# A change to a kernel

A Trainium2 kernel in raw Bass. Each change is traced through the code before it is run; then its result is given, and at the end why.

## The inputs

From the reference program:

~~~python
D_MODEL = 1024
BATCH = 1
SEQ = 256
DEPTH = 2
HEAD_DIM = 64
N_SB_HEADS = 12
SB_WIDTH = N_SB_HEADS * HEAD_DIM
N_MEM_HEADS = 4
MEM_WIDTH = N_MEM_HEADS * HEAD_DIM
MEM_TOKENS = 256
MIX_WIDTH = SB_WIDTH + MEM_WIDTH
POOL_WINDOWS = (2, 4, 8, 16)
N_POOL_GROUPS = len(POOL_WINDOWS)
POOL_WIDTH = SB_WIDTH
POOL_GROUP = POOL_WIDTH // N_POOL_GROUPS
D_FF = -(-8 * D_MODEL // (3 * 256)) * 256
SB_BLOCK = 128
N_A_LAYERS = DEPTH // 2
N_B_LAYERS = DEPTH - N_A_LAYERS
EPS = 1e-6
DEPTH_2 = 1
N_HEADS_A = 8
N_IDX_HEADS = 8
IDX_DIM = 32
TOPK_TOKENS = 256
N_HEADS_B = 8
N_KV_GROUPS_B = 2
HEADS_PER_GROUP = N_HEADS_B // N_KV_GROUPS_B
CMP_BLOCK = 32
CMP_STRIDE = 16
CMP_HIDDEN = 128
SLC_BLOCK = 64
N_SLC_BLOCKS = 16
WINDOW = 512
FORCED_SCORE = 1.0e4
N_BUCKETS = 32
MAX_DISTANCE = 128
D_FF_2 = 4 * D_MODEL
Q_BLOCK_A = 128
Q_BLOCK_B = 64
W_QA = N_HEADS_A * HEAD_DIM
W_KA = HEAD_DIM
W_VA = HEAD_DIM
W_QI = N_IDX_HEADS * IDX_DIM
W_KI = IDX_DIM
W_WI = N_IDX_HEADS
def setup_inputs(seed=0):
    out = dict(first_inputs(seed))
    for name, value in second_inputs(seed + 1).items():
        if name != "x":
            out[name + "_2"] = value
    return out
def setup_inputs(seed=0):
    import zlib
    import numpy as np
    out = dict(_drawn_inputs(seed))
    spreads = {}
    factors = {'mem_norm': 8.0,
     'kv_norm': 2.841,
     'b_norm_mix': 4.897,
     'norm_mix_2': 3.283,
     'cmp_pe_k_2': 8.0,
     'cmp_pe_v_2': 3.078,
     'norm_mlp_2': 3.141,
     'norm_final_2': 2.727}
    for name, (base, spread) in spreads.items():
        noise = np.random.default_rng([zlib.crc32(name.encode()), seed]).standard_normal(out[name].shape)
        drawn = base * np.exp(spread * noise) if base else spread * noise
        out[name] = __import__('jax').numpy.asarray(drawn.astype(out[name].dtype))
    for name, factor in factors.items():
        out[name] = (out[name] * factor).astype(out[name].dtype)
    return out
~~~

## The kernel

This version passes the check below. Parts that the changes do not touch are left out, as marked.

~~~python
import math
from contextlib import ExitStack
import numpy as np
import concourse.bass as bass
from concourse import mybir
S = 256
D = 1024
P = 128
KC = D // P
FF1 = 2816
FF2 = 4096
SB = 768
# ... lines 13 to 23 left out
C_QA, C_KA, C_VA, C_QI, C_KI, C_WI, C_QB, C_KVB, C_GB = 0, 512, 576, 640, 896, 928, 936, 1448, 2216
# ... lines 25 to 32 left out
U0, G0, EMPTIED_BY, PAIR = {}, {}, [], []
# ... lines 34 to 49 left out
def emptied(g, engine):
    return EMPTIED_BY[:g + 1].count(engine)
# ... lines 52 to 61 left out
def build(nc, A):
    fp32, f32r, i32 = mybir.dt.float32, mybir.dt.float32r, mybir.dt.int32
    ACT, ALU, AX = mybir.ActivationFunctionType, mybir.AluOpType, mybir.AxisListType
    ctx = ExitStack()
    with ctx:
# ... lines 67 to 100 left out
        pc = place("pc", 512)
# ... lines 102 to 142 left out
        strip = over("strip", 16 * 384)
# ... lines 144 to 146 left out
        ps = ctx.enter_context(nc.psum_tensor("ps", [P, 8, 512], fp32))
# ... lines 148 to 152 left out
        s_gact, s_gdve = sem("groups_emptied_act"), sem("groups_emptied_dve")
# ... lines 154 to 166 left out
        s_qk, s_qkc = sem("qk_transposed"), sem("qk_copied")
        s_lg, s_m, s_e, s_p = sem("logits"), sem("row_max"), sem("exps"), sem("probs")
# ... lines 169 to 176 left out
        s_x2p, s_x2h, s_x2, s_gel, s_cmpp, s_cmpc = (sem(n) for n in ("cmp_tokens", "cmp_hi", "cmp_lo",
            "cmp_gelu", "cmp_kv", "cmp_kv_copied"))
        s_clr = sem("cmp_logits_read")
        s_uarg, s_tanh = sem("gelu_arg"), sem("gelu_tanh")
        s_clg, s_clm, s_cex, s_cp, s_cpt, s_cptc = (sem(n) for n in ("cmp_logits", "cmp_shifted", "cmp_exps",
# ... lines 182 to 207 left out
        def bank(b, lo=0, hi=512):
            return ps[:, b, lo:hi]
        def both(t, cols, lo, n=512):
# ... lines 211 to 234 left out
        cmx, csum, crec = (tiny[:, 32 + 16 * n:48 + 16 * n] for n in range(3))
# ... lines 236 to 254 left out
        pc_v = pc[:, :].rearrange("p (h n) -> p h n", h=16)[:, :, 0:15]
# ... lines 256 to 278 left out
        def _(sp):
# ... lines 280 to 290 left out
            def load(us, i, src, n=UNIT):
                if not (isinstance(i, int) and us + 4 * i < NRAW):
                    sp.wait_ge(s_mm, 4 * i + us - NRAW + 1)
                sp.dma_start(ring(raw, us)[:, 0:n], src).then_inc(s_raw[us % NRAW], 16)
# ... lines 295 to 341 left out
        def _(pool):
# ... lines 343 to 360 left out
            for n, (rows, part, at) in enumerate(GROUP_PARTS):
                dst, src = (t[rows, :].rearrange("p (z n) -> p z n", z=2)[:, :, lo:lo + 192]
# ... lines 363 to 365 left out
                nc.gpsimd.tensor_copy(dst, src).then_inc(s_gw, 1)
                pool.wait_ge(s_gw, 2 * n + 1)
                nc.gpsimd.tensor_tensor(g_lo[rows, :].rearrange("p (z n) -> p z n", z=2)[:, :, at:at + 192], src,
                                        dst.bitcast(fp32), ALU.subtract).then_inc(s_gw, 1)
# ... lines 370 to 384 left out
            pool.dma_start(strip[:, :].rearrange("p (h c) -> p h c", h=16),
                           bass.AP(A["table"].tensor, 0, [[1, P], [512, 16], [1, 384]])).then_inc(s_strip, 16)
# ... lines 387 to 396 left out
            pool.wait_ge(s_gact, emptied(G0["front"] + 1, "act"))
            copied(X_KC, C_KC + HD, -HD, HD)
            copied(X_VC, C_VC + HD, -HD, HD)
            pool.wait_ge(s_gact, emptied(G0["front"] + 2, "act"))
# ... lines 401 to 403 left out
            pool.wait_ge(s_gact, emptied(G0["front_rest"], "act"))
# ... lines 405 to 418 left out
        def _(act):
# ... lines 420 to 422 left out
            def link(ins):
                chain[0] += 1
                ins.then_inc(s_act, 1)
                act.wait_ge(s_act, chain[0])
# ... lines 427 to 440 left out
            def transposed_hi(k, dsts, banks):
                for r in banks:
                    act.wait_ge(s_tp, 4 * k + r + 1)
                    for j in range(2):
                        for g, hi in dsts:
                            c = 2 * r + j
                            src = bank(4 + r, S * j, S * j + S)
# ... lines 448 to 452 left out
            def enter_norm(norm, prev, set_, dsts, following, rows_first=False, squares_first=False):
# ... lines 454 to 459 left out
                act.wait_ge(s_gdve, emptied(G0[prev], "dve"))
# ... lines 461 to 464 left out
                act.wait_ge(s_gdve, emptied(G0[prev] + 1, "dve"))
# ... lines 466 to 492 left out
            def empty_group(g, view, norm, func=ACT.Copy, hi=512):
# ... lines 494 to 496 left out
                ins.then_inc(s_gact, 1)
# ... lines 498 to 539 left out
            def q_copy(k, dst, b, scale):
                act.wait_ge(s_qk, k)
                A_(dst, bank(b), ACT.Copy, scale=scale).then_inc(s_qkc, 1)
# ... lines 543 to 569 left out
            def corrections(job, counted, bs, b_of):
                if not isinstance(b_of, int) or b_of >= 2:
                    act.wait_ge(s_gdve, emptied(G0[job] - 1, "dve") + b_of - 1)
                A_(slices(slot(mlp_b, bs % 2)), quad_banks(bs % 2, S, 2 * S), ACT.Copy).then_inc(s_cor, 1)
            def gated_act(name, done, norm):
                def body(bs, i, entry=False):
# ... lines 576 to 587 left out
                    A_(h_hi[:, bass.ds(512 * bs + 1024 * i, 512)], slot(mlp_a, bs % 2, 512, 1024), ACT.Copy).then_inc(s_hhi, 1)
# ... lines 589 to 631 left out
            def sb_softplus(p):
                if p == 0:
                    for e in range(2):
                        act.wait_ge(s_abs, e + 1)
                        v = sb_half(sbE, 0, e)
                        link(A_(v, v, ACT.Exp))
# ... lines 638 to 640 left out
                for e in range(2):
# ... lines 642 to 644 left out
                    A_(v, v, ACT.Exp).then_inc(s_act, 1)
# ... lines 646 to 650 left out
            def sb_weights(p):
# ... lines 652 to 654 left out
                A_(sbW[:, 768 * (p % 2):768 * (p % 2) + 768].rearrange("p (z n) -> p z n", z=2),
                   ps[:, SB_BANK[p % 3]:SB_BANK[p % 3] + 2, 0:384], ACT.Exp).then_inc(s_wt, 1)
# ... lines 657 to 688 left out
            act.preload_act_table(ACT.Exp)
# ... lines 690 to 718 left out
            split_hi(U0["front_a"])
# ... lines 720 to 725 left out
            split_hi(U0["front_a"] + 1)
            act.wait_ge(s_gact, emptied(G0["front_rest"], "act"))
            A_(gb.rearrange("p (t n) -> p t n", t=2), both(front, W_FRONT, C_GB, 24), ACT.Exp, scale=-1.0)\
# ... lines 729 to 732 left out
            A_(gth, ga2, ACT.Exp, scale=-2.0).then_inc(s_tanh, 1)
# ... lines 734 to 736 left out
            q_copy(8, ch(TT, 4, 2), 6, HD ** -0.5)
            q_copy(9, ch(TT, 6, 2), 5, HD ** -0.5)
            act.wait_ge(s_cmpp, 1)
            A_(kcmpT, bank(7, 0, 30), ACT.Copy)
            A_(vcmp, bank(7, 128, 256), ACT.Copy).then_inc(s_cmpc, 1)
            split_hi(U0["gates"] + 1)
# ... lines 743 to 750 stand in the diff
                empty_group(G0["gates"] + b, both(gates, 2 * D, 512 * b), "front")
            n, a0 = len(CAUSAL_PAIRS), A0["nsa"]
            for p in range(n + 3):
                if p >= 4 and p % 2 == 0:
                    for end in ends_of(p - 4):
                        pair_hi(end, s_pv, a0 + 2 * p - 4)
                if 2 <= p < n + 2:
                    act.wait_ge(s_pv, a0 + 2 * p - 6)
                    for e in range(2):
                        act.wait_ge(s_pt, a0 + 2 * p - 3 + e)
# ... lines 761 to 763 left out
                if p < n:
                    for e in range(2):
                        a = a0 + 2 * p + e
                        act.wait_ge(s_m, a + 1)
                        for T, (lo, hi) in enumerate(CAUSAL):
                            v = prob_of(p, e, lo, hi)
                            ins = A_(v, v, ACT.Exp, bias=nmax[e][:, T:T + 1], scale=-1.0,
# ... lines 771 to 776 stand in the diff
                    act.wait_ge(s_cpt, 1)
                    A_(pct[:, :], bank(6), ACT.Copy).then_inc(s_cptc, 1)
                if p in GATE_EMPTY:
                    gate_block(GATE_EMPTY[p])
                if p in GATE_SPLIT:
                    split_hi(U0["gates"] + GATE_SPLIT[p])
            act.wait_ge(s_gact, emptied(G0["gates"] + 3, "act"))
# ... lines 784 to 793 left out
            def up2(bs, i, qs=(0, 1)):
# ... lines 795 to 800 left out
                A_(h_hi[:, bass.ds(1024 * bs + 2048 * i, 1024)], slot(mlp_a, bs % 2), ACT.Copy).then_inc(s_hhi, 1)
# ... lines 802 to 831 left out
        def _(dve):
            V = nc.vector
            chain = [0]
            def link(ins):
                chain[0] += 1
                ins.then_inc(s_dve, 1)
                dve.wait_ge(s_dve, chain[0])
            def split_lo(us, i=0, n=UNIT):
                dve.wait_ge(s_hi, us + 1 + 4 * i)
                V.tensor_tensor(ring(w_lo, us)[:, 0:n], ring(raw, us)[:, 0:n],
                                ring(w_hi, us)[:, 0:n].bitcast(fp32), ALU.subtract).then_inc(s_lo, 1)
# ... lines 843 to 848 left out
            def inverse_rms(name, tile=None):
# ... lines 850 to 852 left out
                link(V.scalar_tensor_tensor(v, ssq[:, 0:2][:, at], EPS, ssq[:, 2:4][:, at], ALU.add, ALU.add))
                link(V.tensor_scalar(y.bitcast(i32), v.bitcast(i32), -0.5, float(0x5F3759DF), ALU.mult, ALU.add))
                link(V.scalar_tensor_tensor(g, v, -0.5, y, ALU.mult, ALU.mult))
                for step in range(3):
                    link(V.tensor_tensor(e, g, y, ALU.mult))
                    ins = V.scalar_tensor_tensor(y, e, 1.5, y, ALU.add, ALU.mult)
                    if step < 2:
                        ins.then_inc(s_dve, 1)
                        chain[0] += 1
                        link(V.scalar_tensor_tensor(g, e, 1.5, g, ALU.add, ALU.mult))
                return ins
            def transposed_lo(k, dsts, banks):
                for r in banks:
                    dve.wait_ge(s_nhi, 4 * k + r + 1)
                    for j in range(2):
                        for g, hi, lo in dsts:
                            c = 2 * r + j
                            src, h = bank(4 + r, S * j, S * j + S), ch(hi, c).bitcast(fp32)
                            if g is None:
                                ins = V.tensor_tensor(ch(lo, c), src, h, ALU.subtract)
                            else:
                                ins = V.scalar_tensor_tensor(ch(lo, c), src, gam[:, g + c:g + c + 1], h,
                                                             ALU.mult, ALU.subtract)
# ... lines 876 to 881 left out
            def add_to_x(name, units, nb):
                half_done(name, nb, units)
                if name in ("a_down", "b_down"):
                    for T in range(2):
                        v = tok(x_sb, D, T)[:, 512 * nb:512 * nb + 512]
                        ins = V.scalar_tensor_tensor(v, bank(2 * PAIR[G0[name] + nb] + T), rst[name[0] + "_ffn"][:, T:T + 1], v,
                                                     ALU.mult, ALU.add)
# ... lines 889 to 891 left out
                V.tensor_tensor(v, v, pair_banks(PAIR[G0[name] + nb]), ALU.add).then_inc(s_gdve, 1)
# ... lines 893 to 912 left out
            def pair_lo(end, hi=m_hi, lo=m_lo, his=0):
                o, c = end
                dve.wait_ge(s_ohi, max(o + 1, his))
                V.tensor_tensor(ch(lo, c), out_of(o), ch(hi, c).bitcast(fp32),
                                ALU.subtract).then_inc(s_olo, 1)
# ... lines 918 to 921 left out
            def mem_max(stage, h):
                dve.wait_ge(s_lg, A0[stage] + h + 1)
                V.tensor_reduce(m_max[h], bank(MEM_L[h // 2] + h % 2).rearrange("p (t n) -> p t n", t=2),
                                AX.X, ALU.max, negate=True).then_inc(s_m, 1)
            def mem_norm(stage, h):
                dve.wait_ge(s_e, A0[stage] + h + 1)
                link(V.reciprocal(m_rec[h], m_sum[h]))
# ... lines 929 to 937 left out
            V.memset(pc[:, :], 0.0).then_inc(s_dve, 1)
            chain[0] += 1
            link(V.memset(cw[:, 60:80], 0.0))
            dve.wait_ge(s_idn, 2)
            V.tensor_tensor(stack, ident[0:60, 0:30], ident[0:60, 30:60], ALU.add).then_inc(s_stk, 1)
# ... lines 943 to 950 left out
            def part_lo(n, us=0):
                dve.wait_ge(*((s_hi, us + 1) if n == 3 else (s_inh, 3 * us + n) if us + n else (s_in0, 1)))
                v = slice(UNIT * us + FIRST_PARTS[n], UNIT * us + FIRST_PARTS[n] + 512)
                V.tensor_tensor(w_lo[:, v], raw[:, v], w_hi[:, v].bitcast(fp32), ALU.subtract)\
# ... lines 955 to 985 left out
            dve.wait_ge(s_gdve, emptied(G0["in"] + 1, "dve"))
# ... lines 987 to 1002 left out
            for half in range(2):
                for sums, rows, c0, g in ((SA, slice(0, P), 0, 0), (SA, slice(0, 64), 1, 0),
                                          (SB_, slice(64, P), 1, 1), (SB_, slice(0, P), 2, 1)):
                    c = c0 + 3 * half
                    V.scalar_tensor_tensor(U[rows, c, PAD:], sums[rows, c, PAD:], 1.0 / WINDOWS[g + 2 * half],
                                           U[rows, c, PAD:], ALU.mult, ALU.subtract).then_inc(s_pool, 1)
            def pooled_lo(n):
                dve.wait_ge(s_poolh, n + 1)
                v = slice(3 * S * n, 3 * S * n + 3 * S)
                V.tensor_tensor(pool_lo[:, v].rearrange("p (c n) -> p c n", n=S), U[:, 3 * n:3 * n + 3, PAD:],
                                pool_hi[:, v].rearrange("p (c n) -> p c n", n=S).bitcast(fp32), ALU.subtract)                    .then_inc(s_pooll, 1)
            pooled_lo(0)
            split_lo(U0["mem_b"] + 1)
            def grouped_lo(c):
                dve.wait_ge(s_ghi, c + 1)
                g = 8 * len(GAMMAS) + c
                V.scalar_tensor_tensor(ch(a_lo, c), bank(c % 2, 0, S), gam[:, g:g + 1], ch(a_hi, c).bitcast(fp32),
                                       ALU.mult, ALU.subtract).then_inc(s_glo, 1)
# ... lines 1021 to 1042 left out
            def gated_dve(name, done, norm):
                def body(bs, i, entry=False):
# ... lines 1045 to 1054 left out
                    V.tensor_tensor(slices(t), quad_banks(bs % 2, 0, S), slices(c_), ALU.add).then_inc(s_gdve, 1)
                    dve.wait_ge(s_gdve, emptied(G0[name] - 1, "dve") + b_of + 1)
# ... lines 1057 to 1064 left out
                    cols = bass.ds(512 * bs + 1024 * i, 512)
                    V.tensor_tensor(h_lo[:, cols], h, h_hi[:, cols].bitcast(fp32), ALU.subtract).then_inc(s_hlo, 1)
# ... lines 1067 to 1080 left out
            for c in range(KC):
# ... lines 1082 to 1084 left out
                ins = V.scalar_tensor_tensor(ch(m_lo, c), bank(4 + c // 2, S * (c % 2), S * (c % 2) + S), gam[:, g:g + 1],
                                             ch(m_hi, c).bitcast(fp32), ALU.mult, ALU.subtract)
# ... lines 1087 to 1093 left out
            def queries(nb):
                q = PAIR[G0["q"] + nb]
                V.scalar_tensor_tensor(slices(qTB[:, 1024 * nb:1024 * nb + 1024]), pair_banks(q).rearrange("p b (z n) -> p (b z) n", z=2),
                                       HD ** -0.5, rms_rows.unsqueeze(1).broadcast_to([P, 4, S]), ALU.mult, ALU.mult)\
                    .then_inc(s_gdve, 1)
            dve.wait_ge(s_half, HALF["q"] + 1)
            dve.wait_ge(s_rbq, 1)
            queries(0)
# ... lines 1102 to 1109 left out
            def sb_plus(p, heads=(0, 1)):
                for e in heads:
# ... lines 1112 to 1114 left out
                    V.scalar_tensor_tensor(sb_half(sbL, p, e), bank(SB_BANK[p % 3] + e, 0, 384), 0.0,
                                           sb_half(sbE, p, e), ALU.max, ALU.add).then_inc(s_sbl, 1)
# ... lines 1117 to 1124 left out
            queries(1)
# ... lines 1126 to 1164 left out
            link(inverse_rms("mix2"))
# ... lines 1166 to 1169 left out
            def x2_assemble(n):
                dve.wait_ge(s_x2t, n + 1)
                for par in range(2):
                    for g in range(2):
                        z = S * (g ^ par)
                        src = ps[64 * par:64 * par + 64, 5 + n, z + par:z + par + 1]
                        src = bass.AP(src.tensor, src.offset, [src.ap[0], [2, 16], [16, 15]])
                        pe_ = peT[64 * par:64 * par + 64, 16 * n:16 * n + 1]
                        pe_ = bass.AP(pe_.tensor, pe_.offset, [pe_.ap[0], [1, 16], [0, 15]])
                        dst = pb[64 * par:64 * par + 64, 480 * n:480 * n + 480]\
                            .rearrange("p (j g n) -> p j g n", j=16, g=2)[:, :, g, :]
                        ins = V.tensor_tensor(dst, src, pe_, ALU.add)
                ins.then_inc(s_x2p, 1)
            def x2_lo(n):
                dve.wait_ge(s_x2h, n + 1)
                V.tensor_tensor(x2(n, 1), x2_tokens(n), x2(n, 0).bitcast(fp32), ALU.subtract).then_inc(s_x2, 1)
# ... lines 1186 to 1192 left out
            dve.wait_ge(s_gact, emptied(G0["front"] + 2, "act"))
            V.tensor_scalar(wi.rearrange("p (t n) -> p t n", t=2), both(front, W_FRONT, C_WI, 8), (8 * 32) ** -0.5, None,
                            ALU.mult).then_inc(s_wi, 1)
            split_lo(U0["front_a"])
            def index_sum(h):
                dve.wait_ge(s_rl, h + 1)
                dve.wait_ge(*((s_ac, h) if h else (s_wi, 1)))
                for T, (lo, hi) in enumerate(CAUSAL):
# ... lines 1201 to 1205 left out
                    else:
                        ins = V.scalar_tensor_tensor(s_, r, w, s_, ALU.mult, ALU.add)
# ... lines 1208 to 1212 left out
            split_lo(U0["front_a"] + 1)
            dve.wait_ge(s_gbe, 1)
            link(V.tensor_scalar(gb, gb, -NEG, 1.0, ALU.min, ALU.add))
            V.reciprocal(gb, gb).then_inc(s_gb, 1)
            dve.wait_ge(s_hid, 1)
            link(V.tensor_copy(ga1, bank(7, 0, 60)))
            link(V.tensor_tensor(ga2, ga1, ga1, ALU.mult))
            link(V.tensor_scalar(ga2, ga2, 0.044715, 1.0, ALU.mult, ALU.add))
            link(V.tensor_tensor(ga2, ga2, ga1, ALU.mult))
# ... lines 1222 to 1225 left out
            link(V.tensor_scalar(gth, gth, 1.0, None, ALU.add))
            link(V.reciprocal(gth, gth))
# ... lines 1228 to 1230 left out
            n, a0 = len(CAUSAL_PAIRS), A0["nsa"]
# ... lines 1232 to 1241 left out
                    ins = V.match_replace(sc[:, lo:hi], top8[:, 8 * T:8 * T + 8], sc[:, lo:hi], TAKEN)
                return marked(ins)
            dve.wait_ge(s_strip, 32)
            dve.wait_ge(s_ac, 8)
            for T, (lo, hi) in enumerate(CAUSAL):
                ins = V.tensor_tensor(sc[:, lo:hi], sc[:, lo:hi], caus[:, 256 * T:256 * T + hi - lo], ALU.add)
# ... lines 1248 to 1272 stand in the diff
                link(V.tensor_scalar(csum, csum, 1.0e-30, None, ALU.max))
                link(V.reciprocal(crec, csum))
                dve.wait_ge(s_gb, 1)
                link(V.tensor_tensor(crec.rearrange("p (t n) -> p t n", t=2), crec.rearrange("p (t n) -> p t n", t=2),
                                     gb.rearrange("p (t n) -> p t n", t=2)[:, :, 0:8], ALU.mult))
                V.tensor_tensor(pc_v, pc_v, per_row(crec), ALU.mult).then_inc(s_cp, 1)
            for p in range(n + 3):
                if p >= 4 and p % 2 == 0:
                    ends = ends_of(p - 4)
                    for end in ends:
                        pair_lo(end, his=ends[-1][0] + 1)
                if p < n:
                    u = CAUSAL_PAIRS[p]
                    for e in range(2):
                        a = a0 + 2 * p + e
                        if p >= 2:
# ... lines 1289 to 1295 stand in the diff
                            ins = V.tensor_tensor_reduce(prob_of(p, e, lo, hi), logits_of(p, e, T), b_, -1.0, -NEG,
# ... lines 1297 to 1303 stand in the diff
                        replaced = top_taken(found)
                if p == 1:
                    split_lo(U0["gates"] + 2)
                if p in GATE_SPLIT_LO:
                    split_lo(U0["gates"] + GATE_SPLIT_LO[p])
                if p < n:
                    inverted = []
                    for e in range(2):
                        dve.wait_ge(s_e, a0 + 2 * p + e + 1)
                        inverted.append(marked(V.reciprocal(rrec[e], rsum[e])))
                    for e in range(2):
                        dve.wait_ge(s_dve, inverted[e])
                        for T, (lo, hi) in enumerate(CAUSAL):
                            v, r = prob_of(p, e, lo, hi), rrec[e][:, T:T + 1]
                            if u["gate"] is None:
                                ins = V.tensor_scalar(v, v, r, None, ALU.mult)
                            else:
# ... lines 1321 to 1326 stand in the diff
                    dve.wait_ge(s_dve, replaced)
                    V.tensor_scalar(sel[:, 0:384], sc[:, 0:384], TAKEN, NEG, ALU.not_equal, ALU.mult).then_inc(s_sel, 1)
            gv = gates[:, :].rearrange("p (t n) -> p t n", t=2)
            split_lo(U0["branch_a"])
            split_lo(U0["branch_a"] + 1)
            dve.wait_ge(s_mm, U0["branch_b"] + 2)
            dve.wait_ge(s_sig, 1)
# ... lines 1334 to 1338 left out
            for nb in range(2):
# ... lines 1340 to 1343 left out
                dve.wait_ge(s_gdve, emptied(G0["branch_a"] + nb, "dve"))
                V.tensor_tensor(va, va, vb, ALU.add).then_inc(s_mx, 1)
# ... lines 1346 to 1351 left out
            link(V.tensor_tensor(rms2, rst["mlp2"], rst["mlp2"], ALU.mult))
            def up2(bs, i, qs=(0, 1)):
# ... lines 1354 to 1360 left out
                V.tensor_tensor(slices(t), quad_banks(bs % 2, 0, S), slices(slot(mlp_b, bs % 2)), ALU.add).then_inc(s_gdve, 1)
                dve.wait_ge(s_gdve, emptied(G0["up2"] - 1, "dve") + b_of + 1)
                V.scalar_tensor_tensor(t, t, 0.0, t, ALU.max, ALU.mult).then_inc(s_gh, 1)
                dve.wait_ge(s_hhi, 22 + b_of + 1)
                cols = bass.ds(1024 * bs + 2048 * i, 1024)
                V.tensor_tensor(h_lo[:, cols], t, h_hi[:, cols].bitcast(fp32), ALU.subtract).then_inc(s_hlo, 1)
# ... lines 1367 to 1375 left out
            def last_add(T, n):
                dve.wait_ge(s_last, 2 * T + n + 1)
                lo, hi = LAST_COLUMNS[T][n]
                src = bank(4, 0, 256)
                if n < 2:
                    hi, src = lo + 512, bank(2 * PAIR[G0["down2"] + n] + T)
# ... lines 1382 to 1384 left out
                V.scalar_tensor_tensor(v, src, rms2[:, T:T + 1], v, ALU.mult, ALU.add).then_inc(s_xadd, 1)
# ... lines 1386 to 1390 left out
            def last_mean(T):
                n = len(LAST_COLUMNS[T]) - 1
                dve.wait_ge(s_ssq, NORM["final2"] + 2 * T + n)
                if T:
                    V.scalar_tensor_tensor(var[:, 1:2], last_sum(1, 0), EPS, last_sum(1, 1), ALU.add, ALU.add)\
                        .then_inc(s_mean, 1)
                else:
                    V.tensor_scalar(var[:, 0:1], last_sum(0, 0), EPS, None, ALU.add).then_inc(s_mean, 1)
            def last_rows(T):
# ... lines 1400 to 1403 left out
                link(V.tensor_scalar(e, last_sum(T, n), var[:, T:T + 1], -0.5, ALU.add, ALU.mult))
                dve.wait_ge(s_root, T + 1)
                link(V.reciprocal(g, g))
                link(V.scalar_tensor_tensor(e, e, g, g, ALU.mult, ALU.mult))
                V.scalar_tensor_tensor(y, e, 1.5, g, ALU.add, ALU.mult).then_inc(s_rst, 1)
# ... lines 1409 to 1422 left out
        def _(pe):
            MM = nc.tensor.matmul
# ... lines 1425 to 1427 left out
            def pair_free(g, q):
                before = [h for h in range(g) if q in PAIRS[h]]
                if before:
                    e = EMPTIED_BY[before[-1]]
                    pe.wait_ge(s_gact if e == "act" else s_gdve, emptied(before[-1], e))
            def mult_pieces(us, pieces, parts, first, last, before=None, need=None, inside=None):
                wp = [ring(t, us) for t in (w_hi, w_lo)]
                for n, (c, b, wd, off) in enumerate(pieces):
# ... lines 1436 to 1439 left out
                    for pn, (ap_, wp_) in enumerate(PASSES):
                        if inside and pn == 1:
                            inside()
                        for T in range(2):
                            ins = MM(ps[:, b + T, 0:wd], chT(parts[ap_], c, T), wp[wp_][:, off:off + wd],
# ... lines 1445 to 1450 left out
            def wide_job(name, n, parts, c0=0, before=None, need=None, tail=None, inside=None, between=None,
                         in_parts=False, by_tile=False):
                g = G0[name]
                lim = (c0, c0 + 2 * n - 1)
                def columns(j, nb, ks=(0, 1), inside=None):
                    return mult_pieces(U0[name] + j, [(c0 + 2 * j + k, 2 * PAIR[g + nb], 512, D * k + 512 * nb)
# ... lines 1457 to 1479 left out
                for j in range(first_j, last_j):
# ... lines 1481 to 1483 left out
                    pieces = [(c0 + 2 * j + k, 2 * PAIR[g + nb], 512, D * k + 512 * nb)
# ... lines 1485 to 1499 left out
                if by_tile:
                    for j in (n - 2, n - 1):
                        pe.wait_ge(s_lo, U0[name] + j + 1)
                    for T in range(2):
                        for i, (lo, hi) in enumerate(LAST_COLUMNS[T]):
                            for j in (n - 2, n - 1):
                                for k in range(2):
                                    c = c0 + 2 * j + k
                                    cols = slice(D * k + lo, D * k + hi)
                                    for pn, (ap_, wp_) in enumerate(PASSES):
                                        ins = MM(bank(4 if i == 2 else 2 * PAIR[g + i] + T, 0, hi - lo),
                                                 chT(parts[ap_], c, T),
                                                 ring((w_hi, w_lo)[wp_], U0[name] + j)[:, cols],
                                                 start=(i == 2 and c == c0 + 2 * n - 4 and pn == 0),
# ... lines 1514 to 1547 left out
            def x_flips(prev, nb):
                def call():
                    pe.wait_ge(s_gdve, emptied(G0[prev] + nb, "dve"))
# ... lines 1551 to 1651 left out
            def mem_logits(stage, p, qT, mkT):
                for T in range(2):
                    for e in range(2):
# ... lines 1655 to 1657 left out
                        if T:
                            ins.then_inc(s_lg, 1)
# ... lines 1660 to 1686 left out
            pe.wait_ge(s_gact, emptied(G0["mem_a"], "act"))
            two_chunks(5, mem_keys(0))
            memory_piece(1)
            pe.wait_ge(s_qkc, 1)
# ... lines 1691 to 1764 left out
            def blocks_loop(name, bs, i):
# ... lines 1766 to 1768 left out
                else:
                    pe.wait_ge(s_gdve, emptied(G0[name] - 1, "dve") + b_of - 1)
# ... lines 1771 to 1793 left out
            def b_round(r):
                pe.wait_ge(s_gact, emptied(G0["kv"] + 1, "act"))
                pe.wait_ge(s_qnl, r + 1)
                t, c0 = B_ROUNDS[r]
# ... lines 1798 to 1808 left out
            def query_rows():
                pe.wait_ge(s_qkc, 2)
# ... lines 1811 to 1815 left out
            def sb_scores(p):
# ... lines 1817 to 1832 left out
                for e in range(2):
                    r = slice(64 * e, 64 * e + 64)
                    MM(bank(banks[e], 256, 384), kTB[r, c + P:c + S], qTB[r, c + P:c + S], start=False, stop=False,
                       skip_group_check=True).then_inc(s_z, 1)
            def sb_sums(p):
                for e in range(2):
                    b = SB_BANK[p % 3] + e
                    pe.wait_ge(s_sbl, 2 * p + e + 1)
                    MM(bank(b, 0, 256), sb_tri, sb_half(sbL, p, e, 0, 256), start=False, stop=False,
                       skip_group_check=True)
                    MM(bank(b, 128, 256), sb_ones, sb_half(sbL, p, e, 256, 384), start=False, stop=False,
                       skip_group_check=True)
                    MM(bank(b, 256, 384), sb_tri, sb_half(sbL, p, e, 256, 384), start=False, stop=True,
                       skip_group_check=True).then_inc(s_tri, 1)
            def sb_values(p):
# ... lines 1848 to 1851 left out
                for e in range(2):
                    v0 = SB + HD * (2 * p + e)
                    MM(outs[e], tok(kvB, 2 * SB, 0)[:, v0:v0 + HD], sb_half(sbW, p, e, 0, 256), start=True, stop=False)
                for e in range(2):
                    v0 = SB + HD * (2 * p + e)
                    ins = MM(outs[e][:, P:S], tok(kvB, 2 * SB, 1)[:, v0:v0 + HD], sb_half(sbW, p, e, 256, 384),
# ... lines 1858 to 1885 left out
            pe.wait_ge(s_qkc, 5)
            pe.wait_ge(s_neg, 1)
            pe.wait_ge(s_idr, 1)
            pe.wait_ge(s_gdve, emptied(G0["q"], "dve"))
# ... lines 1890 to 1903 left out
            for p in range(5):
                sb_sums(p)
                if p == 1:
                    pe.wait_ge(s_gdve, emptied(G0["q"] + 1, "dve"))
# ... lines 1908 to 1940 left out
            def flip128(b, col, src, cols, src_col):
                for T in range(2):
                    ins = nc.tensor.transpose(bank(b, col + P * T, col + P * T + P),
                                              src[:, cols * T + src_col:cols * T + src_col + P], ident[:, :])
                return ins
            def cmp_flips():
                pe.wait_ge(s_gact, emptied(G0["front"] + 1, "act"))
# ... lines 1948 to 1955 left out
            def cmp_products(n):
# ... lines 1957 to 1961 left out
                for j in range(16):
                    at = 966 * n + 60 * j
                    ins = MM(ps[0:66, 7, 256 * n:256 * n + 256].rearrange("p (z n) -> p z n", z=2), m_hi[:, at:at + 66],
                             both_halves(us)[:, :, P * j:P * j + P], start=j == 0, stop=j == 15)
                ins.then_inc(s_mm, 1)
            def cmp_hidden():
                pe.wait_ge(s_stk, 1)
                pe.wait_ge(s_acc, 2)
                for n in range(2):
                    for z in range(2):
                        ins = MM(bank(7, 30 * n, 30 * n + 30), acc[:, 256 * n + P * z:256 * n + P * z + P], stack,
                                 start=z == 0, stop=z == 1)
                ins.then_inc(s_hid, 1)
            def index_products(four):
                if four:
                    pe.wait_ge(s_rl, 4)
                    pe.wait_ge(s_gact, emptied(G0["front_rest"], "act"))
                else:
                    pe.wait_ge(s_gact, emptied(G0["front"] + 2, "act"))
                for T, (lo, hi) in enumerate(CAUSAL):
                    for q in range(4):
                        r = slice(32 * q, 32 * q + 32)
                        c0 = S * (8 + four) + P * T
                        ins = MM(bank(INDEX_BANK[4 * four + q], lo, hi), TT[r, c0:c0 + P], TT[r, 11 * S:11 * S + hi - lo],
# ... lines 1986 to 1988 left out
            def queries(b, col):
                two_chunks(b, lambda c, T: tok(front, W_FRONT, T)[:, col + P * c:col + P * c + P])
# ... lines 1991 to 1994 left out
            def index_inputs():
                pe.wait_ge(s_gact, emptied(G0["front"] + 2, "act"))
                pe.wait_ge(s_pec, 1)
                queries(4, C_QI)
# ... lines 1999 to 2002 left out
            def cmp_kv():
                pe.wait_ge(s_gel, 1)
                for q in range(4):
                    MM(ps[32 * q:32 * q + 32, 7, 0:30], w2[:, 32 * (q % 2):32 * (q % 2) + 32], gel[:, 0:30],
                       start=True, stop=True)
                for g in range(2):
                    for q in range(4):
                        ins = MM(ps[32 * q:32 * q + 32, 7, P + HD * g:P + HD * g + HD], cw[:, 30 + 15 * g:62 + 15 * g],
                                 w2[:, HD:2 * HD], start=True, stop=True)
                ins.then_inc(s_cmpp, 1)
            def q_head(slot0, h, T):
                return TT[64 * (h % 2):64 * (h % 2) + 64, S * (slot0 + h // 2) + P * T:S * (slot0 + h // 2) + P * T + P]
            def cmp_logits():
                pe.wait_ge(s_cmpc, 1)
                pe.wait_ge(s_qkc, 9)
                for T in range(2):
# ... lines 2019 to 2025 stand in the diff
                pe.wait_ge(s_cp, 1)
                pe.wait_ge(s_qkc, 12)
                for hh in range(2):
                    for T in range(2):
                        ins = nc.tensor.transpose(bank(6, S * hh + P * T, S * hh + P * T + P),
                                                  pc[:, S * T + P * hh:S * T + P * hh + P], ident[:, :])
                ins.then_inc(s_cpt, 1)
            def front_a_piece(n):
                us, g = U0["front_a"] + n // 4, G0["front_a"]
# ... lines 2035 to 2041 left out
            def gate_piece(n):
                u, k = n // 4, n % 4
                us, g = U0["gates"] + u, G0["gates"] + u // 2
                if n % 8 == 0:
                    group_free(g)
                if k == 0:
                    pe.wait_ge(s_lo, us + 1)
                ins = mult_pieces(us, [(4 * (u % 2) + k, 2 * PAIR[g], 512, 512 * k)], AH, 0, KC - 1)
                if k == 3:
                    ins.then_inc(s_mm, 1)
# ... lines 2052 to 2061 left out
            pe.wait_ge(s_qkc, 7)
# ... lines 2063 to 2071 left out
            queries(6, C_QB)
            front_a_piece(3)
            front_a_piece(4)
            pe.wait_ge(s_rl, 6)
            queries(5, C_QB + 256)
            cmp_kv()
            front_a_piece(5)
# ... lines 2079 to 2092 stand in the diff
                    return MM(logits_of(p, e, T), q_head(u["q"], u["head"] + e, T),
                              TT[64 * e:64 * e + 64, k0:k0 + P * (T + 1)], start=True, stop=True)
                if p % 2 == 0:
                    product(0, 1).then_inc(s_lb, 1)
                    product(1, 0)
                    product(1, 1).then_inc(s_lg, 1)
                    product(0, 0).then_inc(s_lg, 1)
                else:
                    product(0, 0)
                    product(1, 0)
                    product(0, 1).then_inc(s_lg, 1)
                    pe.wait_ge(s_lb, p // 2 + 1)
                    product(1, 1).then_inc(s_lg, 1)
            def pair_transposes(p):
                pe.wait_ge(s_ptc, a0 + 2 * p - 4)
                for e in range(2):
                    pe.wait_ge(s_p, a0 + 2 * p + e + 1)
# ... lines 2110 to 2113 left out
            def pair_values(p):
                u = CAUSAL_PAIRS[p]
                o, v = u["out"], [tok(front, W_FRONT, T)[:, u["v"]:u["v"] + HD] for T in range(2)]
                pe.wait_ge(s_ptc, a0 + 2 * p - 2)
# ... lines 2118 to 2120 left out
                if u["cmp"]:
                    for e in range(2):
                        h = u["head"] + e
                        q0 = 32 * (h % 4)
                        MM(outs[e], vcmp[q0:q0 + 15, HD * (h // 4):HD * (h // 4) + HD],
                           pct[q0:q0 + 15, S * (h // 4):S * (h // 4) + S], start=True, stop=False)
                for e in range(2):
                    MM(outs[e], v[0], probT_of(p, e)[:, 0:S], start=u["first"] and not u["cmp"], stop=False)
                for e in range(2):
# ... lines 2130 to 2150 stand in the diff
            pe.wait_ge(s_cptc, 1)
            pe.wait_ge(s_qkc, 13)
            for p in range(0, n, 2):
                pair_transposes(p)
                gate_piece(8 + 2 * p)
                pair_transposes(p + 1)
                for k in range(3):
                    gate_piece(9 + 2 * p + k)
                pair_values(p)
                pair_values(p + 1)
                if p + 4 < n:
                    pair_logits(p + 4)
                    pair_logits(p + 5)
            pe.wait_ge(s_olo, O0["dsa"])
            pe.wait_ge(s_m, a0 + 2 * n)
            wide_job("branch_b", 2, MH, c0=4)
# ... lines 2167 to 2199 left out
B_ROUNDS = [("k", 0), ("k", 2), ("k", 4), ("m", 0)]
# ... lines 2201 to 2217 left out
CAUSAL_PAIRS = []
# ... lines 2219 to 2310 left out
~~~

## The check

Each version is built for the chip and then run in the instruction-level simulator with its race detector on. The run must end, and the outputs must be finite and agree with the reference within bounds. A version can fail by a data race, a semaphore race, a deadlock, NaN or inf, wrong values, a read of memory that it has not written, or a refusal by the build. The simulator fills memory that was never written with NaN and refuses most reads of bytes that still belong to an earlier tile.

## Change 1, to the kernel above

~~~diff
--- before.py
+++ after.py
@@ -743,8 +743,6 @@
             q_copy(10, ch(TT, 12, 2), 4, 1.0)
             front_block("front_a", 0, U0["front_a"] + 2, 0)
             q_copy(11, ch(TT, 14, 2), 7, 1.0)
-            act.wait_ge(s_clm, 1)
-            A_(pc_v, pc_v, ACT.Exp).then_inc(s_cex, 1)
             split_hi(U0["gates"] + 2)
             def gate_block(b):
                 act.wait_ge(s_mm, U0["gates"] + 2 * b + 2)
@@ -771,6 +769,8 @@
                                      accum_out=rsum[e][:, T:T + 1])
                         ins.then_inc(s_e, 1)
                 if p == 0:
+                    act.wait_ge(s_clm, 1)
+                    A_(pc_v, pc_v, ACT.Exp).then_inc(s_cex, 1)
                     q_copy(12, ch(TT, 0, 2), 6, HD ** -0.5)
                 if p == 1:
                     q_copy(13, ch(TT, 2, 2), 7, HD ** -0.5)
@@ -1248,25 +1248,26 @@
             ins.then_inc(s_cau, 1)
             split_lo(U0["gates"])
             split_lo(U0["gates"] + 1)
-            dve.wait_ge(s_clg, 1)
-            for T in range(2):
-                for odd in range(2):
-                    v = pc[:, 256 * T:256 * T + 256].rearrange("p (h z n) -> p h z n", h=4, z=2)[:, :, odd, 0:15]
-                    at = (8 + odd) * 384 + 224 + 128 * T
-                    b_ = strip[:, at:at + 1]
-                    b_ = bass.AP(b_.tensor, b_.offset, [b_.ap[0], [768, 4], [-16, 15]])
-                    src = bank(5 + odd, 60 * T, 60 * T + 60).rearrange("p (h n) -> p h n", h=4)
-                    ins = V.tensor_tensor(v, src, b_, ALU.add)
-            ins.then_inc(s_clr, 1)
-            dve.wait_ge(s_clr, 1)
-            def per_row(t):
-                return bass.AP(t.tensor, t.offset, [t.ap[0], [1, 16], [0, 15]])
-            link(V.tensor_reduce(cmx, pc_v, AX.X, ALU.max))
-            link(V.tensor_scalar(cmx, cmx, -1.0e20, None, ALU.max))
-            V.tensor_tensor(pc_v, pc_v, per_row(cmx), ALU.subtract).then_inc(s_clm, 1)
             dve.wait_ge(s_cau, 1)
             for _k in range(TOPS_AHEAD):
                 replaced = top_taken(top_found())
+            def per_row(t):
+                return bass.AP(t.tensor, t.offset, [t.ap[0], [1, 16], [0, 15]])
+            def cmp_shift():
+                dve.wait_ge(s_clg, 1)
+                for T in range(2):
+                    for odd in range(2):
+                        v = pc[:, 256 * T:256 * T + 256].rearrange("p (h z n) -> p h z n", h=4, z=2)[:, :, odd, 0:15]
+                        at = (8 + odd) * 384 + 224 + 128 * T
+                        b_ = strip[:, at:at + 1]
+                        b_ = bass.AP(b_.tensor, b_.offset, [b_.ap[0], [768, 4], [-16, 15]])
+                        src = bank(6 + odd, 60 * T, 60 * T + 60).rearrange("p (h n) -> p h n", h=4)
+                        ins = V.tensor_tensor(v, src, b_, ALU.add)
+                ins.then_inc(s_clr, 1)
+                dve.wait_ge(s_clr, 1)
+                link(V.tensor_reduce(cmx, pc_v, AX.X, ALU.max))
+                link(V.tensor_scalar(cmx, cmx, -1.0e20, None, ALU.max))
+                V.tensor_tensor(pc_v, pc_v, per_row(cmx), ALU.subtract).then_inc(s_clm, 1)
             def cmp_norm():
                 dve.wait_ge(s_cex, 1)
                 link(V.tensor_reduce(csum, pc_v, AX.X, ALU.add))
@@ -1289,7 +1290,7 @@
                             dve.wait_ge(s_pt, a - 3)
                         if u["sel"]:
                             dve.wait_ge(s_selb, u["bias"] + e + 1)
-                        dve.wait_ge(s_lg, a0 + 2 * (p if p < 2 else p | 1) + 2)
+                        dve.wait_ge(s_lg, a0 + 2 * (p | 1) + 2)
                         for T, (lo, hi) in enumerate(CAUSAL):
                             b0 = 384 * (u["bias"] + e) + TABLE_J0 + 128 * T
                             b_ = sel_strip(u["bias"] + e, lo, hi) if u["sel"] else strip[:, b0:b0 - (hi - lo):-1]
@@ -1297,7 +1298,7 @@
                                                          ALU.add, ALU.min, nmax[e][:, T:T + 1])
                         ins.then_inc(s_m, 1)
                 if p == 0:
-                    cmp_norm()
+                    cmp_shift()
                 for k in range(TOP_STEPS.get(p, 0)):
                     found = top_found()
                     if k + 1 < TOP_STEPS[p]:
@@ -1321,6 +1322,8 @@
                                 g = 24 * T + u["gate"] + e
                                 ins = V.tensor_scalar(v, v, r, gb[:, g:g + 1], ALU.mult, ALU.mult)
                         ins.then_inc(s_p, 1)
+                if p == 0:
+                    cmp_norm()
                 if p in TOP_STEPS:
                     replaced = top_taken(found)
                 if p == max(TOP_STEPS):
@@ -2019,7 +2022,7 @@
                     for h in range(8):
                         c0 = 60 * T + 15 * (h // 2)
                         r = slice(64 * (h % 2), 64 * (h % 2) + 64)
-                        ins = MM(bank(5 + h % 2, c0, c0 + 15), q_head(4, h, T),
+                        ins = MM(bank(6 + h % 2, c0, c0 + 15), q_head(4, h, T),
                                  kcmpT[r, 15 * (h // 4):15 * (h // 4) + 15], start=True, stop=True)
                 ins.then_inc(s_clg, 1)
             def cmp_transposes():
@@ -2079,14 +2082,13 @@
             pe.wait_ge(s_rl, 8)
             keys(4, C_KS, X_KS, 5)
             front_a_piece(6)
-            cmp_logits()
             front_a_piece(7)
             keys(7, C_KW, X_KW, 6)
             pe.wait_ge(s_idr, 1)
             n, a0 = len(CAUSAL_PAIRS), A0["nsa"]
             def pair_logits(p):
                 u = CAUSAL_PAIRS[p]
-                if p < 2 or p % 2 == 0:
+                if p % 2 == 0:
                     pe.wait_ge(s_m, a0 + 2 * p)
                 def product(e, T):
                     k0 = S * u["k"][e]
@@ -2130,21 +2132,21 @@
                     MM(outs[e][:, P:S], v[1], probT_of(p, e)[:, S:S + P], start=False, stop=u["last"])\
                         .then_inc(s_pv, 1)
             gate_piece(0)
-            pe.wait_ge(s_clr, 1)
-            pe.wait_ge(s_qkc, 10)
-            pe.wait_ge(s_gact, emptied(G0["front_a"], "act"))
-            pair_logits(0)
             gate_piece(1)
             gate_piece(2)
-            queries(6, C_QA)
+            pe.wait_ge(s_gact, emptied(G0["front_a"], "act"))
             pe.wait_ge(s_qkc, 11)
+            cmp_logits()
+            pair_logits(0)
             pair_logits(1)
             gate_piece(3)
             gate_piece(4)
+            pe.wait_ge(s_clr, 1)
+            queries(6, C_QA)
+            gate_piece(5)
             queries(7, C_QA + 256)
-            gate_piece(5)
+            gate_piece(6)
             cmp_transposes()
-            gate_piece(6)
             gate_piece(7)
             pair_logits(2)
             pair_logits(3)
~~~

### Trace

**Step 1. The hunks, in order.**
- ACT: the wait on `s_clm` and the Exp over `pc_v` (inc `s_cex`) leave the place before `split_hi(U0["gates"] + 2)`.
- ACT, p == 0: the same two lines return after the pair's Exps and before `q_copy(12, ...)`.
- DVE: the inline compressed-logit block becomes `cmp_shift()`, after the `TOPS_AHEAD` rounds. It reads banks 6 and 7 instead of 5 and 6, and touches `pc`, `cmx`, `s_clg`, `s_clr`, `s_clm`.
- DVE: the `s_lg` wait for p < 2 becomes `a0 + 2 * (p | 1) + 2`.
- DVE: `cmp_shift()` takes the place of `cmp_norm()`, and `cmp_norm()` moves behind the p = 0 probability scaling.
- PE: `cmp_logits` writes `bank(6 + h % 2)` and moves behind `gate_piece(2)`.
- PE: `pair_logits(1)` loses its `s_m` wait.
- PE: the waits on `s_clr`, `s_qkc`, `s_gact` and the gate pieces are reordered. The wait on `s_qkc` 10 goes, and 11 is waited for instead.

**Step 2. Are banks 6 and 7 free when `cmp_logits` writes them?** Bank 6 last held `queries(6, C_QB)`, read by `q_copy(8, ..., 6, ...)`. Bank 7 held the compressed keys and values, read before `s_cmpc`, and then `keys(7, C_KW, X_KW, 6)`, read by `q_copy(11, ..., 7, 1.0)`. PE now runs `pe.wait_ge(s_qkc, 11)` before `cmp_logits()`, so all of these reads are over. Head h uses rows 64·(h%2) and bank 6 + h%2, so each row tile has its own bank. The highest column is 60 + 45 + 15 = 120, matching the DVE slice `60 * T` to `60 * T + 60`. The rule on row tiles is met.

**Step 3. Who overwrites banks 6 and 7 next?** `queries(6, C_QA)` now follows `pe.wait_ge(s_clr, 1)`, and `queries(7, C_QA + 256)` comes later on the same queue. `s_clr` rises on the last of four DVE adds. VectorE is a strict FIFO, and the following reduce relied on this same single increment, so it covers both banks. `cmp_transposes` rewrites bank 6 after `s_cp` 1 and `s_qkc` 12, hence after `q_copy(12)`.

**Step 4. Could the pair logits share bank 6 or 7?** The definition of `logits_of` is left out. In the old order `queries(6, C_QA)` followed `pair_logits(0)` with no wait on its reader, and `queries(7, ...)` followed `pair_logits(1)` likewise. Those programs passed, so the unread logits of pairs 0 and 1 lay outside those banks. Old waits before `pair_logits(0)` were `s_clr` (bank 5 or 6), `s_qkc` 10 (bank 4) and the emptying of front_a. The new order has `s_qkc` 11, which includes 9 (bank 5) and 10, and keeps `s_gact`. Bank 5 no longer holds compressed logits, so losing `s_clr` there costs nothing.

**Step 5. Does pair 1 collide with pair 0?** The old code let pair 1 start only after `s_m` reached a0 + 2. Now PE issues pair 0 as (0,1), (1,0), (1,1), (0,0) and pair 1 as (0,0), (1,0), (0,1), then a wait on `s_lb` >= 1, then (1,1). The increment sits on pair 0's product (0,1), so different row tiles meeting in a shared bank are ordered. Pairs 2 and 3 already run this way. Against DVE: for p = 0 the wait is a0 + 2·1 + 2 = a0 + 4, and for p = 1 it is also a0 + 4. Both pairs have then been written before DVE reads either. For p = 2 the value stays a0 + 8. Only a layout special to p < 2 could break this, and that line is unseen.

**Step 6. Are the operands of the later `cmp_logits` still alive?** `q_head(4, ...)` reads TT slots 4 to 7. In between, ACT copies to slots 12 to 15. Slots 0 to 3 are written by `q_copy(12)` and `(13)`, after `s_clr`. `kcmpT` has its placement left out. Probability buffers are written by DVE only after `s_lg` a0 + 4, behind `cmp_logits` on PE, where matmuls complete in order. `front_block` and `q_copy(11)` do come earlier than the new reads; an overlay with them cannot be excluded, nor does anything printed suggest it.

**Step 7. Does the scaling of pair 0 read `gb` too early?** It may use `gb[:, g:g + 1]`, and `cmp_norm`, whose `dve.wait_ge(s_gb, 1)` used to stand before it, now stands after it. The skill page "VectorE: DVE Perf Modes" says that the DRAIN does not protect a same-engine read-after-write, so a wait is needed. `V.reciprocal(gb, gb)` is followed by `link(V.tensor_copy(ga1, bank(7, 0, 60)))`, which waits for a later DVE instruction to complete. On a FIFO engine that covers the reciprocal.

**Step 8. `pc` and the small tiles.** The adds write `pc_v`; `s_clr` precedes the reduce; two `link` calls protect `cmx`; `s_clm` precedes ACT's Exp; `s_cex` precedes `cmp_norm`; `s_cp` precedes the transposes. Each handover has its wait. `cmx` is now written while `nmax` and `rsum` of pair 0 are in use. Previously `csum` and `crec`, its neighbours in `tiny`, were. Placement of `nmax` and `rsum` is left out. The strip is read after `s_strip` 32, before `s_sel` is raised at the end of the top steps.

**Step 9. Chain counts.** `cmp_shift` and `cmp_norm` advance `chain[0]` between `found` and `top_taken(found)`, but marks are absolute values and a wait on a lower one is met. `per_row` is defined before both uses.

**Step 10. Can the three engines wait in a ring?**
- PE passes gate pieces 0 to 2. Pieces 0 to 3 use unit 0, whose low split DVE makes first. Then front_a and `s_qkc` 11 come from ACT lines ahead of its loop.
- PE goes on through both pair logits and pieces 3 and 4; piece 4 needs the low split of gates + 1, also before DVE's loop. `s_mm` for gates + 0 rises at piece 3, before PE waits on `s_clr`, so a ring wait for that unit is met.
- DVE p = 0: `s_lg` a0 + 4 is met, `s_m` rises, `cmp_shift` raises `s_clr` and `s_clm`, then `s_e` is waited for.
- ACT p = 0: `s_m`, Exps, `s_e`, then `s_clm`, `s_cex`, then `q_copy(12)`, fed by PE after `s_clr`.
- DVE scales, then `cmp_norm` gets `s_cex` and raises `s_cp`. PE passes `cmp_transposes`, piece 7, and `pair_logits(2)` with `s_m` a0 + 4 from DVE p = 1, whose own `s_lg` is already met.
- ACT p = 1 takes `q_copy(13)` and then `s_cpt`, both reached by PE. A middle trip, p = 4, and the last are unchanged. No cycle appears.

**Step 11. Weighing.** The bank move, readers and waits were changed together. The riskiest new access is `pair_logits(1)` without its `s_m` wait, closed by the DVE wait at a0 + 4 and the `s_lb` wait. The remaining doubts are the unseen placements of `kcmpT`, `nmax` and `rsum`, and the unseen bank map. The forecast is a pass; if it fails, a data race is the likeliest way.

Verdict before the run: it passes the check (chance of passing: 86 in 100).

### Result

The version failed with a data race.

~~~text
PsumBankConflict: PSUM bank conflict (core 0): PE WRITE(ps) and the earlier Activation READ(ps) both use PSUM bank 7, partitions 0-31, and nothing orders them: the earlier instruction is Activation instruction #379 and engine PE is only synchronized with Activation instructions through #374.
Prior Instruction I-1403 : ACT Activation out=[dt.float32@cw_71_set+290:[[736, 128], [1, 128]]] in=[dt.float32@ps_set+3712:[[4096, 128], [1, 128]], 0, 1, 0] func=ActivationFunctionType.Copy  update:S[cmp_kv_copied]++1
Current Instruction I-6479 :  PE Matmult out=[dt.float32@ps_set+3584:[[4096, 128], [1, 128]]] in=[dt.float32@ident_55_set:[[128, 128], [1, 128]], dt.float32@front_103_set+1960:[[4480, 128], [1, 128]]] start_tensor_calc=True stop_tensor_calc=True is_transpose=True tile_size=(128, 128) tile_position=(0, 0) 
~~~

## Trying a fix

PE transposes into `ps` at offset 3584 = 7·512, column 0 of bank 7. The earlier Activation #379 reads offset 3712, which is `A_(vcmp, bank(7, 128, 256), ACT.Copy)`, and raises `s_cmpc`. PE is synchronized only through #374. The transpose, reading `front`, is most likely the first of `keys(7, C_KW, X_KW, 6)`. Before the change, `cmp_logits()` stood ahead of that call, and its `pe.wait_ge(s_cmpc, 1)` also guarded bank 7. Moving `cmp_logits()` behind `gate_piece(2)` took that guard away: step 2 counted the read as over, but the keys are written before either wait it names. A repair must order `keys(7, ...)` after the `vcmp` copy. Waiting on `s_cmpc` directly before it does so and leaves `cmp_logits` at its new place.

~~~diff
--- before.py
+++ after.py
@@ -2084,4 +2084,5 @@
             front_a_piece(6)
             front_a_piece(7)
+            pe.wait_ge(s_cmpc, 1)
             keys(7, C_KW, X_KW, 6)
             pe.wait_ge(s_idr, 1)
~~~

The increment of `s_cmpc` sits on the named read, and ACT's earlier copies from banks 5, 6 and 7 precede it, so waiting for it closes the conflict. `cmp_kv()` is already issued by then, and the old program waited for the same count even earlier, so no ring or changed count arises. The remaining risk is a second fault behind this one, in the unseen placements or in `pair_logits(1)` without its `s_m` wait; the printed waits make that less likely. Chance of passing: 85 in 100.

The patched version passed the check.

The run confirms that the added wait closes the conflict and that nothing else fails the check; the patched version was not run on a chip. It cures the fault: the kernel before the change had the same wait earlier on PE's queue, so no part of the change is given up. That `keys` issues the transpose rests on its left-out body. Step 2 names one wait, `pe.wait_ge(s_qkc, 11)`, so "either wait it names" is false.

## Why change 1 failed

The Trainium skill's "PSUM — Partial Sum Buffer" decides the case: accesses by two engines to one bank and quadrant need a semaphore between them, at different columns too. Before the change the first line of `cmp_logits()` supplied it for everything behind that call on PE's queue.

The increment of `s_cmpc` is on the second copy, and ScalarE's queue is strict FIFO, so the `kcmpT` copy from bank 7 is covered too.

On a chip an overlap raises `PSUM_COLLISION` with wrong read data, and an early transpose would replace compressed keys or values not yet copied.

The trace in hindsight. Step 2 went wrong. It wrote that bank 7 held the compressed keys and values, "read before `s_cmpc`, and then `keys(7, C_KW, X_KW, 6)`", and took that succession as ordered. It checked whether bank 7 was free for the moved `cmp_logits()`, not for the write that the call used to precede.

Step 1 recorded the move without listing `pe.wait_ge(s_cmpc, 1)` among the things that left the old place. Step 4 listed old waits before `pair_logits(0)` and omitted it as well. No step looked at `keys(7, ...)` as an instruction that had lost a guard. Step 9 also misplaced `cmp_shift`: it runs before the `found = top_found()` loop, and of the two only `cmp_norm` stands between `found` and `top_taken(found)`; this slip has no part in the failure.

The printed code was enough to see the lost wait: the body of `cmp_logits` opens with it, and the diff removes the call shortly above `keys(7, ...)`.

Step 11 named the wrong riskiest access: the patched version passes without restoring pair 1's `s_m` wait.

To carry over. When a call is moved later on an engine's queue, list the waits inside its body and, for every instruction that it used to precede, find which remaining wait orders its accesses after the conflicting accesses of other engines that those waits covered. In PSUM, any access by another engine to the same bank and quadrant conflicts.
